# A change to a kernel

A Trainium2 kernel in raw Bass. Each change is traced through the code before it is run; then its result is given, and at the end why.

## The inputs

From the reference program:

~~~python
D_MODEL = 1024
BATCH = 1
SEQ = 256
DEPTH = 1
DEC_BATCH = 1
DEC_SEQ = 64
PAST_LEN = 256
CHUNK = 64
EPS = 1e-6
MLSTM_HEADS = 4
MLSTM_HEAD_DIM = D_MODEL // MLSTM_HEADS
MLSTM_WIDTH = MLSTM_HEADS * MLSTM_HEAD_DIM
CONV_W = 4
GMLP_GROUPS = 4
GMLP_WIDTH = D_MODEL
GMLP_GROUP_DIM = GMLP_WIDTH // GMLP_GROUPS
GMLP_CHUNK = 128
N_MEM = 256
MEM_HEADS = 4
MEM_HEAD_DIM = D_MODEL // MEM_HEADS
MEM_WIDTH = MEM_HEADS * MEM_HEAD_DIM
N_BRANCH = 3
N_GROUPS = 4
EXPERTS_PER_GROUP = 8
N_EXPERTS = N_GROUPS * EXPERTS_PER_GROUP
TOP_K = 2
D_EXPERT = 256
IN_COLS = 4 * MLSTM_WIDTH + 2 * MLSTM_HEADS + 2 * GMLP_WIDTH + MEM_WIDTH + N_BRANCH * D_MODEL
kernel_name = "hybrid_mlstm_gmlp_memattn_hmoe_step"
~~~

The reference program's inputs, by name, type and shape:

~~~text
x_prompt: float32 [1, 256, 1024]
x_sample: float32 [1, 64, 1024]
mem_prompt: float32 [1, 256, 1024]
cache_mem_k: float32 [1, 1, 256, 4, 256]
cache_mem_v: float32 [1, 1, 256, 4, 256]
state_mlstm_C: float32 [1, 1, 4, 256, 256]
state_mlstm_n: float32 [1, 1, 4, 256]
state_mlstm_m: float32 [1, 1, 4]
state_mlstm_conv: float32 [1, 1, 3, 2048]
norm_mix_g: float32 [1, 1024]
w_in: float32 [1, 1024, 10248]
mlstm_i_b: float32 [1, 4]
mlstm_f_b: float32 [1, 4]
mlstm_conv_w: float32 [1, 4, 2048]
mlstm_conv_b: float32 [1, 2048]
mlstm_norm_g: float32 [1, 1024]
gmlp_norm_g: float32 [1, 1024]
gmlp_norm_b: float32 [1, 1024]
gmlp_w_s: float32 [1, 4, 128, 128]
gmlp_b_s: float32 [1, 4, 128]
mem_norm_g: float32 [1, 1024]
w_mem_k: float32 [1, 1024, 1024]
w_mem_v: float32 [1, 1024, 1024]
w_br_mlstm: float32 [1, 1024, 1024]
w_br_gmlp: float32 [1, 1024, 1024]
w_br_mem: float32 [1, 1024, 1024]
w_out: float32 [1, 1024, 1024]
norm_moe_g: float32 [1, 1024]
w_router_group: float32 [1, 1024, 4]
b_router_group: float32 [1, 4]
w_router_expert: float32 [1, 1024, 32]
b_router_expert: float32 [1, 32]
w_exp_gate: float32 [1, 32, 1024, 256]
w_exp_up: float32 [1, 32, 1024, 256]
w_exp_down: float32 [1, 32, 256, 1024]
norm_final_g: float32 [1024]
~~~

## The kernel

This version passes the check below. Parts that the changes do not touch are left out, as marked.

~~~python
import numpy as np
from contextlib import ExitStack
import concourse.bass as bass
from concourse import mybir
FP32 = mybir.dt.float32
FP32R = mybir.dt.float32r
I32 = mybir.dt.int32
U32 = mybir.dt.uint32
ALU = mybir.AluOpType
ACT = mybir.ActivationFunctionType
AX = mybir.AxisListType
D = 1024
KC = D // 128
TP, TS = 256, 64
T = TP + TS
TILES = [(0, 128), (128, 128), (256, 64)]
H, HD = 4, 256
CW = 4
NMEM = 256
G, EPG, DE = 4, 8, 256
E = G * EPG
GW = EPG + 2
EPS = 1e-6
QSCALE = HD ** -0.5
RING = 2
UW = 2048
# ... lines 27 to 32 left out
NS = 7
# ... lines 34 to 40 left out
AT = {what: u for u, what in enumerate(STREAM)}
# ... lines 42 to 45 left out
P_MIX, P_MEM, P_MOE, P_HN, P_CW, P_CB, P_ALL = 0, 8, 16, 24, 32, 96, 112
def make_steps():
    units, steps = [], []
    def step(kind, *args, ring="ms", eng="D", **kw):
        steps.append(dict(kind=kind, args=args, ring=ring, eng=eng, **kw))
    def unit(*what):
# ... lines 52 to 65 stand in the diff
            n = unit(name, col + u * 512, kh)
            for i in range(tiles):
                step(kind, u, kh, i, ring="pj", eng=engs[i], unit=n, last=i == tiles - 1, held=kh == 0, of=(kind, u, 0, i) if kh else None)
                after(u, kh, i)
    for kind in ("memk", "memv"):
        for u in range(2):
            wide(kind, "w_" + kind[:3] + "_" + kind[3], 0, u, 2, "AA", lambda u, kh, i: early.pop(0)())
    step("paramsync", ring=None, eng=None)
    for u in range(4):
        n = unit("w_in", MQ0 + u * 256)
        for c in (2 * u, 2 * u + 1):
            step("mq", c, ring="pj", eng="A", unit=n, last=c % 2 == 1)
# ... lines 78 to 165 left out
_by_name = {}
# ... lines 167 to 180 left out
def build_kernel(nc, ins, outs):
    I, O = ins, outs
    ctx = ExitStack()
    with ctx:
        def sb(name, shape, dt=FP32):
            return ctx.enter_context(nc.sbuf_tensor(name, shape, dt))
        def sem(name):
            return ctx.enter_context(nc.semaphore(name))
# ... lines 189 to 218 left out
        mn_r = rounded("mn_r", BR0, 2, KC, NMEM)
        br_r = rounded("br_r", BR0, 2, KC, T)
        RING0 = region(RING * UW)
        ringw = at(RING0, RING, UW)
        SP0 = region(2 * 2 * UW)
        unit_r = [rounded(f"unit_r{k}", SP0 + k * 2 * UW, 2, UW) for k in range(2)]
# ... lines 225 to 229 left out
        mem_tm = at(Q0, 2, D)
        xnT = at(Q0 + 2 * D, KC, T)
        mnT = at(Q0 + 2 * D + KC * T, KC, NMEM)
# ... lines 233 to 246 left out
        memk = take(2, D)
# ... lines 248 to 253 left out
        prows = at(B0 + 2 * D, 128)
# ... lines 255 to 310 left out
        before = sb("before", [128, 128])
# ... lines 312 to 355 left out
        pj = ctx.enter_context(nc.psum_tensor("pj", [128, 4, 512], FP32))
        ms = ctx.enter_context(nc.psum_tensor("ms", [128, 4, 512], FP32))
        BANKS = {"pj": pj, "ms": ms, "hx": ms}
        s_x, s_mem, s_par, s_par2, s_par3, s_ws = sem("x_loaded"), [sem("mem_loaded0"), sem("mem_loaded1")], sem("gate_params_loaded"), sem("rows_loaded"), sem("late_params_loaded"), sem("ws_loaded")
        s_const = sem("constants")
        s_gains, s_wifz, s_cvz = sem("gains_loaded"), sem("gate_weights_cleared"), sem("conv_cleared")
# ... lines 362 to 367 left out
        ready = {"pj": sem("pj_ready"), "ms": sem("ms_ready"), "hx": sem("hx_ready")}
        freed = {(r, e): sem(f"{r}_evacuated_{e}") for r in ("pj", "ms", "hx") for e in "AD"}
        unit_full = [sem(f"unit_full{i}") for i in range(RING)]
        dchain = sem("dve_chain")
        achain = sem("act_chain")
        s_g1, s_g2, s_g3, s_g4 = sem("gates_abs"), sem("gates_log"), sem("gates_rows"), sem("gates_exp")
# ... lines 374 to 391 left out
        s_nfg, s_gpk = sem("nf_g_loaded"), sem("moe_gain_loaded")
        s_lgx, s_lge, s_route, s_pone = sem("router_arg"), sem("router_exp"), sem("routed"), sem("expert_weights_split")
# ... lines 394 to 401 stand in the diff
        m_full = [sem(f"expert_unit_full{i}") for i in range(NS)]
        m_hi, m_lo, m_used = sem("unit_high"), sem("unit_rest"), sem("unit_used")
# ... lines 404 to 415 left out
        NPJ, NMS = len(_ring_steps["pj"]), len(_ring_steps["ms"])
        def done(*name):
            s = _by_name[name]
# ... lines 419 to 423 left out
            return m_full[u % NS], 32 * (u // NS + 1) + 32 * len(range(u % NS, NU, NS)) * lv
        def bank_of(s):
# ... lines 426 to 438 stand in the diff
                    if u == 0:
                        sp.wait_ge(*done("br", 0, 7))
                    elif u == 1:
                        sp.wait_ge(*done("gate", 1, 7))
                    elif u == 2:
                        sp.wait_ge(*done("br", 1, 7))
                        sp.wait_ge(s_gvout, 16)
                    elif u == 4:
                        for j, i in enumerate(RES_ORDER[3]):
                            t0, n = TILES[i]
                            sp.wait_ge(*done("res", 3, i))
                            sp.dma_start(x_rows[t0:t0 + n, :], x_tm[0:n, i, :]).then_inc(s_rows, 16)
                        sp.wait_ge(ready["pj"], NPJ)
                    elif u == 5:
                        sp.wait_ge(u_lo, len(UNITS))
                    elif u == 6:
                        sp.wait_ge(s_logits, 1)
                elif u < NS:
                    sp.wait_ge(m_used, NU * (lv - 1) + range(u, NU, NS)[-1] + 1)
                else:
                    sp.wait_ge(m_used, NU * lv + u - NS + 1)
                dst = raw_w[u % NS]
                if part == "D":
                    for k in range(2):
                        sp.dma_start(dst[:, k * D:(k + 1) * D], I["w_exp_down"][0, x, k * 128:(k + 1) * 128, :]).then_inc(m_full[u % NS], 16)
                else:
                    k0 = 0 if part == "A" else 4
                    for j, name in enumerate(("w_exp_gate", "w_exp_up")):
# ... lines 467 to 477 stand in the diff
                w = 512 if part else 256
                r0 = part[0] * 512 if part else 0
                src = I[name][0, r0:r0 + UW // w * 128, col:col + w].rearrange("(k p) n -> p k n", p=128)
                sp.dma_start(ringw[:, n % RING, :].rearrange("p (k n) -> p k n", n=w), src).then_inc(unit_full[n % RING], 16)
# ... lines 482 to 487 left out
            sp.wait_ge(s_more, 1)
            need = sp.value_load(more[0:1, 0:1], min_val=0, max_val=LEVELS - 1)
            with sp.If(need >= 1):
                with sp.Fori(1, LEVELS) as lv:
                    with sp.If(need >= lv):
# ... lines 493 to 495 left out
        def _(pe):
            mm, tr = nc.tensor.matmul, nc.tensor.transpose
# ... lines 498 to 504 left out
            PARTS = ((0, 0), (0, 1), (1, 0))
# ... lines 506 to 518 left out
            for s in STEPS:
                kind, a = s["kind"], s["args"]
                if kind == "logits":
# ... lines 522 to 525 left out
                    for i, (t0, n) in enumerate(TILES):
                        last = mm(ms[0:n, 3, i * 64:i * 64 + G + E], hnT[:, c, t0:t0 + n], wr[:, c, :], start=c + i == 0, stop=c == KC - 1, skip_group_check=True)
# ... lines 528 to 537 left out
                elif s["ring"] == "hx":
                    for e in "AD":
                        pe.wait_ge(freed["ms", e], _seen["ms", e])
# ... lines 541 to 547 stand in the diff
                    c = a[-1]
                    src = xn_r
                    if kind == "mq":
                        pe.wait_ge(s_xnl, 3)
                    if kind == "br":
                        src = u_r if a[0] == 1 else br_r
# ... lines 554 to 558 left out
                            pe.wait_ge(s_ul, 8)
                    last = project_parts(s, 128, T, lambda k, p, q: (w[:, p, k, (c % 2) * 128:(c % 2) * 128 + 128], src[:, q, k, :]))
                elif kind in ("memk", "memv"):
# ... lines 562 to 574 stand in the diff
                    if i == 2:
                        pe.wait_ge(s_pair, 2 if kind == "v" else 4)
                        x_s = pair_v if kind == "v" else pair_gv
                        last = project_half(s, 128, kh, 2, lambda k, m: (x_s[:, 4 * kh + k, :, :], w[:, m, k, :]))
                    else:
                        last = project_half(s, n, kh, 3, lambda k, m: (xn_r[:, PARTS[m][0], 4 * kh + k, t0:t0 + n], w[:, PARTS[m][1], k, :]))
                elif kind == "res":
                    t0, n = TILES[a[1]]
# ... lines 583 to 585 left out
                    else:
                        for k in range(KC):
                            if a == (0, 0):
                                pe.wait_ge(s_mixl, k + 1)
                            for m, (p, q) in enumerate(PARTS):
                                last = mm(b[0:n, 0:256], mix_r[:, p, k, t0:t0 + n], w[:, q, k, :], start=k + m == 0, stop=k == KC - 1 and m == 2)
                elif kind == "xT":
                    i, half = a
                    n = TILES[i][1]
                    pe.wait_ge(s_xs, i + 1)
                    for j in range(4):
# ... lines 597 to 603 stand in the diff
                    pe.wait_ge(s_const, 1)
                    pe.wait_ge(s_gains, 32)
                    last = tr(b[:, 0:16], prows[0:16, :], ident[0:16, 0:16])
                elif kind == "params":
                    pe.wait_ge(s_par2, 16 * 4)
                    last = tr(b[:, 0:P_ALL], prows[0:P_ALL, :], ident[0:P_ALL, 0:P_ALL])
                elif kind == "state":
                    pe.wait_ge(s_srows, 32)
                    last = tr(b[:, 0:56], srows[0:56, :], ident[0:56, 0:56])
                elif kind == "gates":
                    pe.wait_ge(s_par, 16 * 5)
                    pe.wait_ge(*done("xT", 2, 1))
# ... lines 616 to 626 left out
                elif kind == "ka":
                    h, which = a
                    if which == 0:
                        pe.wait_ge(*done("memk", h // 2, 1, 1))
                    else:
                        pe.wait_ge(s_cachek[h % 2], 16 * (h // 2 + 1))
                    for dk in range(2):
                        for j in range(2):
                            src = memk[:, j, h * HD + dk * 128:h * HD + dk * 128 + 128] if which == 0 else cmk[:, h % 2, j, dk * 128:dk * 128 + 128]
# ... lines 636 to 714 left out
                elif kind == "sp":
# ... lines 716 to 719 left out
                    for i, (t0, n) in enumerate(TILES):
                        last = mm(b[:, t0:t0 + n], gv_tm[:, i, c * 128:c * 128 + 128], wsT[:, g, 0:n], start=True, stop=True)
                elif kind == "hnT":
                    c, = a
                    for i in RES_ORDER[c // 2]:
                        t0, n = TILES[i]
                        pe.wait_ge(*done("res", c // 2, i))
                        last = tr(b[:, t0:t0 + n], x_tm[0:n, i, c * 128:(c + 1) * 128], ident[0:n, 0:n])
                elif kind == "ranks":
                    pe.wait_ge(s_route, 1)
                    ohc = ohg.rearrange("p i g -> p (i g)")
                    mm(b[:, 0:3 * G], before[:, :], ohc, start=True, stop=False)
                    mm(b[:, G:3 * G], ones128[:, :], ohc[:, 0:2 * G], start=False, stop=False)
                    last = mm(b[:, 2 * G:3 * G], ones128[:, :], ohc[:, 0:G], start=False, stop=True)
                elif kind == "totals":
# ... lines 735 to 741 stand in the diff
                    keep_busy(2)
            def slot_tokens(lv):
                until(pe, m_xgl, 2 * G * lv)
                if isinstance(lv, int):
                    pe.wait_ge(s_tokid, 1)
                for g in range(G):
                    pe.wait_ge(m_onehot, G * lv + g + 1)
                    b = pj[:, 0, :] if g else ms[:, 3, :]
                    for i in range(3):
                        last = mm(b[:, 2 * g:2 * g + 2], og[:, i, g, :], tokid[:, i, :], start=i == 0, stop=i == 2)
# ... lines 752 to 768 left out
            def slot_weights(lv):
                pe.wait_ge(s_pone, 1)
                until(pe, m_htl, E * lv)
                for g in range(G):
                    for part in range(2):
                        for i in range(3):
                            cs = slice(g * GW, (g + 1) * GW)
# ... lines 776 to 778 left out
            def gate_up(lv, x, part):
                u, g = AT[x, part], x // EPG
                k0 = 0
                if part == "A":
                    until(pe, m_hid, E * lv + x - 1)
                else:
                    k0 = 4
# ... lines 786 to 793 left out
                for j, (k, xp, wp) in enumerate(order):
                    if x % EPG == 0 and j < 8 and wp == 0:
                        pe.wait_ge(m_xgh, KC * (G * lv + g) + k0 + k + 1)
# ... lines 797 to 859 left out
        def _(act):
            af = nc.scalar.activation
            chained = [0]
            def link(ins):
# ... lines 864 to 869 stand in the diff
            act.dma_start(prows[P_CB:P_CB + 16, :], I["mlstm_conv_b"][0, :].rearrange("(c p) -> c p", p=128)).then_inc(s_par2, 16)
            act.dma_start(srows[0:48, :], I["state_mlstm_conv"][0, 0].rearrange("j (c p) -> (j c) p", p=128)).then_inc(s_srows, 16)
            act.dma_start(gpk[:, :], I["norm_moe_g"][0, :].rearrange("(p k) -> p k", k=KC)).then_inc(s_gpk, 16)
            act.dma_start(srows[48:56, :], I["state_mlstm_n"][0, 0].rearrange("h (c p) -> (h c) p", p=128)).then_inc(s_srows, 16)
            act.wait_ge(s_init, 1)
            af(sd[:, 23:24], var[:, 23:24], ACT.Sqrt)
            def unit_first_part(n):
                act.wait_ge(unit_full[n % RING], 16 * (n // RING + 1))
                if n - RING in _half_units:
                    act.wait_ge(u_half, _half_units.index(n - RING) + 1)
# ... lines 880 to 888 stand in the diff
                act.wait_ge(*loaded(lv, u))
                af(w_r[u % NS][:, 0, :], raw_w[u % NS], ACT.Copy).then_inc(m_hi, 1)
# ... lines 891 to 898 left out
            for s in STEPS:
                kind, a = s["kind"], s["args"]
                mine = s["ring"] and s["eng"] == "A" and not s.get("held")
                if mine:
                    b, free = bank_of(s), freed[s["ring"], "A"]
# ... lines 904 to 914 stand in the diff
                        af(xs_tm[0:n, i, :], x_tm[0:n, i, :], ACT.Square, accum_out=ssx[0:n, i:i + 1]).then_inc(s_ss, 1)
                    act.wait_ge(s_var, 2)
                    af(sd[:, 0:3], var[:, 0:3], ACT.Sqrt).then_inc(s_sd, 1)
                elif kind == "xT" and a[1] == 1:
                    i = a[0]
                    t0, n = TILES[i]
                    act.wait_ge(*done("xT", i, 1))
                    af(xn_r[:, 0, :, t0:t0 + n], xnT[:, :, t0:t0 + n], ACT.Copy).then_inc(s_xnh, 1)
# ... lines 923 to 936 stand in the diff
                    af(rows[0:H, R_AB, :], rows[0:H, R_EX, :], ACT.Ln, bias=1.0).then_inc(s_g2, 1)
                elif kind == "gates_exp":
# ... lines 939 to 949 left out
                elif kind in ("memk", "memv") and mine:
                    u, _, i = a
                    dst = memk if kind == "memk" else memv
                    if kind == "memk" and (u, i) == (0, 0):
                        act.wait_ge(s_rsm, 1)
                    af(dst[:, i, u * 512:u * 512 + 512], b[:, 0:512], ACT.Copy, scale=rs[:, 3 + i:4 + i]).then_inc(free, 1)
                elif kind == "mq":
                    af(mqT[:, a[0], :], b[:, 0:T], ACT.Copy, scale=QSCALE).then_inc(free, 1)
# ... lines 958 to 966 left out
                elif kind == "av":
                    h, which = a
                    t0, n = (0, TP) if which == 0 else (TP, TS)
                    act.wait_ge(ready["ms"], s["at"] + 1)
                    af(br_r[:, 0, 2 * h:2 * h + 2, t0:t0 + n], bank_of(s)[:, 0:2 * n].rearrange("p (a t) -> p a t", t=n), ACT.Copy).then_inc(s_avh, 1)
# ... lines 972 to 992 left out
                elif kind == "v" and a[1] == 1:
                    u, _, i = a
                    n = TILES[i][1]
                    if i == 2:
                        act.wait_ge(ready["pj"], s["at"] + 1)
                    af(v_tm[0:n, i, 2 * u:2 * u + 2, 0:HD], bank_of(s)[0:n, :].rearrange("p (a d) -> p a d", d=HD), ACT.Copy).then_inc(s_top if i == 2 else free, 1)
                elif kind == "cvT":
                    af(cvs[:, a[0], :], b[0:48, 0:128], ACT.Copy).then_inc(free, 1)
                elif kind == "nT":
                    af(nrow[:, :], b[0:4 * H, 0:128], ACT.Copy).then_inc(free, 1)
# ... lines 1003 to 1011 left out
                elif kind == "c1" and a[1] == 0:
# ... lines 1013 to 1016 left out
                    af(c1p[:, dk, 0:HD + 1], b[:, 0:HD + 1], ACT.Copy).then_inc(free, 1)
# ... lines 1018 to 1023 left out
                elif kind == "heads_done":
# ... lines 1025 to 1028 left out
                    act.dma_start(gn_g, I["gmlp_norm_g"][0, :].partition_broadcast(128)).then_inc(s_gng, 16)
                    act.dma_start(gn_b, I["gmlp_norm_b"][0, :].partition_broadcast(128)).then_inc(s_gng, 16)
                elif kind == "gv" and a[1] == 1:
# ... lines 1032 to 1034 left out
                    if i == 2:
                        act.wait_ge(ready["pj"], s["at"] + 1)
                        af(g_, bank_of(s)[0:n, :], ACT.Copy).then_inc(s_top, 1)
# ... lines 1038 to 1043 left out
                elif kind == "hT" and a[1] == 1:
# ... lines 1045 to 1049 left out
                    af(br_r[:, 0, :, t0:t0 + n], oT[:, :, t0:t0 + n], ACT.Copy).then_inc(s_hTh, 1)
                elif kind == "sp":
# ... lines 1052 to 1057 left out
                    af(u_r[:, 0, c, :], uT[:, c, :], ACT.Copy).then_inc(s_uh, 1)
                elif kind == "br" and a[0] == 1:
                    c = a[1]
                    if c == 0:
                        act.wait_ge(*done("br", 0, 7))
                        act.wait_ge(*done("sp", 7))
                        act.dma_start(nf_g, I["norm_final_g"].partition_broadcast(128)).then_inc(s_nfg, 16)
                    act.wait_ge(s_mix, 16 + c + 1)
                    af(mix_r[:, 0, c, :], mixT[:, c, :], ACT.Copy).then_inc(s_mixh, 1)
# ... lines 1067 to 1087 left out
                elif kind == "hnT" and a[0] % 2 == 0:
                    c, = a
                    af(hnT[:, c, :], b[:, 0:T], ACT.Copy, scale=prT[:, P_MOE + c:P_MOE + c + 1]).then_inc(free, 1)
# ... lines 1091 to 1102 left out
            def slot_x_high(lv, g):
# ... lines 1104 to 1108 left out
                for half in range(2):
                    act.wait_ge(m_rowT, 2 * (G * lv + g) + half + 1)
                    for j in range(4):
                        k = 4 * half + j
                        af(xg[g % 2][:, k, 0, :], banks[:, 2 + half, j * SLOTS:(j + 1) * SLOTS], ACT.Copy, scale=gpk[:, k:k + 1]).then_inc(m_xgh, 1)
            def silu_gate(lv, x):
# ... lines 1115 to 1118 left out
                af(sgh[:, x % 2, :], pj[:, x % 2, 0:DE], ACT.Silu, scale=comb[:, x // EPG, EPG:EPG + 1]).then_inc(m_silu, 1)
            def hidden_high(lv, x):
# ... lines 1121 to 1123 left out
                af(hidT[:, x % 2, 0, :, :].rearrange("p a b -> p (a b)"), ms[:, x % 2, 0:DE], ACT.Copy).then_inc(m_hth, 1)
# ... lines 1125 to 1133 left out
            def level(lv):
# ... lines 1135 to 1161 left out
                af(y_, y_, ACT.Copy, scale=rs[:, G - 1:G]).then_inc(m_yfin, 1)
# ... lines 1163 to 1171 left out
        def _(dve):
# ... lines 1173 to 1178 left out
            def refine(k, c0, c1, signal=None):
# ... lines 1180 to 1187 left out
                else:
                    last.then_inc(signal, 1)
# ... lines 1190 to 1215 left out
            def slot_index(lv, k):
# ... lines 1217 to 1219 left out
                else:
                    v.tensor_copy(slot_token[:, 1:G], pj[:, 0, 0:2 * G].rearrange("p (g a) -> p g a", a=2)[:, 1:G, 0]).then_inc(m_index, 1)
            def output_rows():
                v.tensor_scalar(slot_out[:, 0:1], ms[:, 3, 1:2], float(NO_ROW), None, ALU.add).then_inc(m_outrow, 1)
                v.tensor_scalar(slot_out[:, 1:G], pj[:, 0, 0:2 * G].rearrange("p (g a) -> p g a", a=2)[:, 1:G, 1], float(NO_ROW), None, ALU.add).then_inc(m_outrow, 1)
            def slot_x_rest(lv, g):
                if g == 0 and isinstance(lv, int):
                    dve.wait_ge(s_gpk, 16)
                banks = pj if g == 0 else ms
                for half in range(2):
                    dve.wait_ge(m_xgh, KC * (G * lv + g) + 4 * half + 4)
                    for j in range(4):
                        k = 4 * half + j
                        ins = v.scalar_tensor_tensor(xg[g % 2][:, k, 1, :], banks[:, 2 + half, j * SLOTS:(j + 1) * SLOTS], gpk[:, k:k + 1], xg[g % 2][:, k, 0, :],
                                                     ALU.mult, ALU.subtract)
                    ins.then_inc(m_xgl, 1)
            def unit_second_part(n):
                dve.wait_ge(u_hi, n + 1)
                v.tensor_tensor(unit_r[n % RING][:, 1, :], ringw[:, n % RING, :], unit_r[n % RING][:, 0, :], ALU.subtract).then_inc(u_lo, 1)
# ... lines 1239 to 1244 stand in the diff
            def conv(c):
                dve.wait_ge(*done("qk", c))
                link(v.tensor_copy(raw[:, c % 4, SRAW:SRAW + CW - 1], stT[:, 0:48].rearrange("p (j c) -> p c j", c=16)[:, c, :]))
                r, o = raw[:, c % 4, :], cvb[:, c % 2, :]
                for j in range(CW - 1):
                    ins = v.scalar_tensor_tensor(o, r[:, j:j + CONVW], prT[:, P_CW + 16 * j + c:P_CW + 16 * j + c + 1], o, ALU.mult, ALU.add)
# ... lines 1251 to 1253 left out
            def heads_rest(i):
                t0, n = TILES[i]
                rest(br_r[:, 1, :, t0:t0 + n], oT[:, :, t0:t0 + n], br_r[:, 0, :, t0:t0 + n], s_hTh, i + 1, s_hTl)
            for s in STEPS:
                kind, a = s["kind"], s["args"]
                mine = s["ring"] and s["eng"] == "D" and not s.get("held")
                if (mine and kind != "router") or kind == "sc":
                    b, free = bank_of(s), freed[s["ring"], "D"]
                    dve.wait_ge(ready[s["ring"]], s["at"] + 1)
                if kind == "memnorm":
                    dve.wait_ge(s_ss, 2)
# ... lines 1265 to 1271 stand in the diff
                    v.tensor_copy(nt[:, 22:23], var[:, 0:1]).then_inc(s_var, 1)
                    refine(2, 0, 3)
                    for i, (t0, n) in enumerate(TILES):
                        v.tensor_scalar(xs_tm[0:n, i, :], x_tm[0:n, i, :], rs[0:n, i:i + 1], None, ALU.mult).then_inc(s_xs, 1)
                elif kind in ("xT", "memT"):
                    i, half = a
                    n = TILES[i][1]
                    dst, t0, p0 = {"xT": (xnT, TILES[i][0], P_MIX), "memT": (mnT, i * 128, P_MEM)}[kind]
# ... lines 1280 to 1290 stand in the diff
                elif kind == "params":
                    v.tensor_copy(prT[:, 16:P_ALL], b[:, 16:P_ALL]).then_inc(free, 1)
                    dve.wait_ge(*done("params"))
                elif kind == "state":
                    v.tensor_copy(stT[:, :], b[:, 0:56]).then_inc(free, 1)
                    dve.wait_ge(*done("state"))
                elif kind == "gates":
                    v.tensor_scalar(rows[0:H, R_IG, :], b[0:H, 0:T], ib[:, 0:1], None, ALU.add)
                    v.tensor_copy(rows[0:H, R_F, :], b[32:32 + H, 0:T]).then_inc(free, 1)
                    dve.wait_ge(*done("gates"))
                    link(v.tensor_scalar(rows[0:H, R_F, :], rows[0:H, R_F, :], fb[:, 0:1], None, ALU.add))
                    v.scalar_tensor_tensor(rows[0:H, R_AB, :], rows[0:H, R_F, :], -1.0, rows[0:H, R_F, :], ALU.mult, ALU.max).then_inc(s_g1, 1)
                elif kind == "xrest":
                    j, = a
                    t0, n = TILES[j]
# ... lines 1306 to 1320 left out
                elif kind == "bc":
# ... lines 1322 to 1325 left out
                    v.tensor_scalar(wt[:, h, 0:256], r[:, 0:256], cols[:, 0, 0, h:h + 1], 0.0, ALU.add, ALU.min)
                    v.tensor_scalar(wt[:, h, 256:384], r[:, 128:256], cols[:, 1, 0, h:h + 1], 0.0, ALU.add, ALU.min)
                    v.tensor_scalar(wt[0:64, h, 384:WTW], r[0:64, TP:T], cols[0:64, 2, 0, h:h + 1], 0.0, ALU.add, ALU.min).then_inc(s_wbcin, 1)
# ... lines 1329 to 1335 stand in the diff
                    dve.wait_ge(s_cvz, 1)
                elif kind == "wsT":
                    v.tensor_copy(wsT[:, :, :].rearrange("p g t -> p (g t)"), b[:, :]).then_inc(free, 1)
# ... lines 1339 to 1368 left out
                elif kind == "attention_done":
# ... lines 1370 to 1373 left out
                    dve.wait_ge(*done("state"))
# ... lines 1375 to 1383 left out
                elif kind == "ss":
# ... lines 1385 to 1390 left out
                    for dk in range(2):
                        ins = v.tensor_tensor(qpT[:, h % 2, dk, :], qkT[:, 2 * h + dk, TP:T], wbc[:, h, 0:TS], ALU.mult)
# ... lines 1393 to 1420 left out
                elif kind == "hT":
# ... lines 1422 to 1427 left out
                    for j in range(4):
                        c = 4 * half + j
                        ins = v.scalar_tensor_tensor(oT[:, c, t0:t0 + n], b[:, j * 128:j * 128 + n], prT[:, P_HN + c:P_HN + c + 1], oT[:, c, t0:t0 + n], ALU.mult, ALU.mult)
# ... lines 1431 to 1456 left out
                elif kind == "sp":
# ... lines 1458 to 1468 left out
                    dve.wait_ge(*done("sp", c))
# ... lines 1470 to 1513 left out
                elif kind == "lgt":
                    dve.wait_ge(s_logits, 1)
                    for i, (t0, n) in enumerate(TILES):
                        ins = v.scalar_tensor_tensor(lg[0:n, i, :], ms[0:n, 3, i * 64:i * 64 + G + E], rs[0:n, 20 + i:21 + i], wrb[0:n, :], ALU.mult, ALU.add)
# ... lines 1518 to 1525 left out
                elif kind == "ranks":
                    ins = v.scalar_tensor_tensor(key, b[:, 0:3 * G].rearrange("p (i g) -> p i g", g=G), 1.0, ohg, ALU.add, ALU.mult)
# ... lines 1528 to 1534 left out
                    for i in range(3):
                        ins = v.tensor_tensor(masked[:, i, :, :], lg[:, i, G:].rearrange("p (g e) -> p g e", e=EPG), ohg[:, i, :].unsqueeze(2).to_broadcast([128, G, EPG]), ALU.mult)
# ... lines 1537 to 1544 left out
                elif kind == "totals":
# ... lines 1546 to 1558 left out
                    for k in range(2):
                        ins = v.tensor_tensor(one[k], iota[:, 0:E].unsqueeze(1).to_broadcast([128, 3, E]), eid[:, :, k:k + 1].to_broadcast([128, 3, E]), ALU.is_equal)
# ... lines 1561 to 1568 left out
                    for k in range(2):
                        ins = v.tensor_tensor(pone[k], one[k], pw[:, :, k:k + 1].to_broadcast([128, 3, E]), ALU.mult)
                    link(ins)
                    wide = weights.rearrange("p i (g e) -> p i g e", e=GW)
                    for i in range(3):
                        v.tensor_copy(wide[:, i, :, EPG:GW], rs[:, 20 + i:21 + i].unsqueeze(2).to_broadcast([128, G, 2]))
                        ins = v.tensor_tensor(wide[:, i, :, 0:EPG], pone[0][:, i, :].rearrange("p (g e) -> p g e", e=EPG), pone[1][:, i, :].rearrange("p (g e) -> p g e", e=EPG), ALU.add)
# ... lines 1576 to 1582 left out
            def hidden(lv, x):
                dve.wait_ge(m_silu, E * lv + x + 1)
                until(dve, m_ht, E * lv + x - 1)
                v.scalar_tensor_tensor(hid[:, x % 2, :], pj[:, x % 2, DE:2 * DE], comb[:, x // EPG, x % EPG:x % EPG + 1], sgh[:, x % 2, :], ALU.mult, ALU.mult).then_inc(m_hid, 1)
# ... lines 1587 to 1590 left out
            def y_add(lv, g, half):
# ... lines 1592 to 1596 left out
                v.tensor_tensor(x_, x_, pj[:, 2 + half, :], ALU.add).then_inc(m_yadd, 1)
            def level(lv):
# ... lines 1599 to 1630 left out
                for half in range(2):
                    cs = slice(half * 512, half * 512 + 512)
                    dve.wait_ge(m_gss, 2 * (G * lv + G - 1) + half + 1)
                    v.tensor_tensor(y_[:, cs], y_[:, cs], nf_g[:, cs], ALU.mult).then_inc(m_ygain, 1)
# ... lines 1635 to 1656 left out
        def _(pool):
# ... lines 1658 to 1675 left out
            def pair_samples(dst, x_r):
                for part in range(2):
                    g.tensor_copy(dst[:, :, part, :], x_r[:, part, :, TP:T]).then_inc(s_pair, 1)
            def load_cache_k(h):
                pool.dma_start(cmk[:, h % 2, :, :], I["cache_mem_k"][0, 0, :, h, :].rearrange("(j p) d -> p j d", p=128)).then_inc(s_cachek[h % 2], 16)
            def load_cache_v(h):
                pool.dma_start(cmv[:, h % 2, :, :], I["cache_mem_v"][0, 0, :, h, :].rearrange("(j p) d -> p j d", p=128)).then_inc(s_cachev[h % 2], 16)
            def load_state(h):
                pool.dma_start(C0[:, h % 2, :, 0:HD], I["state_mlstm_C"][0, 0, h].rearrange("(k p) e -> p k e", p=128)).then_inc(s_c0[h % 2], 16)
            g.memset(wif, 0.0).then_inc(s_wifz, 1)
            pool.wait_ge(s_wifz, 1)
            for c0, col in ((0, I0), (32, F0)):
                pool.dma_start(wif[:, :, c0:c0 + H], I["w_in"][0, :, col:col + H].rearrange("(k p) n -> p k n", p=128)).then_inc(s_par, 16)
            pool.dma_start(ib[:, :], I["mlstm_i_b"][0, :].rearrange("(h a) -> h a", a=1)).then_inc(s_par, 16)
            pool.dma_start(fb[:, :], I["mlstm_f_b"][0, :].rearrange("(h a) -> h a", a=1)).then_inc(s_par, 16)
# ... lines 1691 to 1701 left out
            for s in STEPS:
# ... lines 1703 to 1752 left out
                elif kind == "c1" and a[2] == 1:
                    h, seq, _ = a
                    pool.wait_ge(*done("c1", h, seq, 1))
                    C, src, out = ((O["mlstm_C_prompt"], c1p, s_c1out), (O["mlstm_C_sample"], c1s, s_s1out))[seq]
# ... lines 1757 to 1815 left out
def kernel(**inputs):
# ... lines 1817 to 1820 left out
    for name in INS:
        a = np.ascontiguousarray(inputs[name])
        arrays["in_" + name] = a
        ins[name] = nc.dram_tensor("in_" + name, a.shape, mybir.dt.from_np(a.dtype), kind="ExternalInput").ap()
    for name, shape in OUTS:
        outs[name] = nc.dram_tensor("out_" + name, shape, FP32, kind="ExternalOutput").ap()
# ... lines 1827 to 1830 left out
~~~

## The check

Each version is built for the chip and then run in the instruction-level simulator with its race detector on. The run must end, and the outputs must be finite and agree with the reference within bounds. A version can fail by a data race, a semaphore race, a deadlock, NaN or inf, wrong values, a read of memory that it has not written, or a refusal by the build. The simulator fills memory that was never written with NaN and refuses most reads of bytes that still belong to an earlier tile.

## Change 1, to the kernel above

~~~diff
--- before.py
+++ after.py
@@ -52,14 +52,12 @@
         units.append(what)
         return len(units) - 1
     step("gains")
-    for half in range(2):
-        for i in range(2):
-            step("memT", i, half)
-    step("memnorm", ring=None, eng=None)
+    step("memT", 0, 0)
+    step("memT", 1, 0)
     xT = lambda i: lambda: (step("xT", i, 0), step("xT", i, 1))
     x_rest = lambda i: lambda: step("xrest", i, ring=None, eng=None)
-    early = [lambda: None, lambda: step("xnorm", ring=None, eng=None), lambda: step("params"), lambda: step("state"),
-             xT(0), xT(1), xT(2), lambda: None, lambda: step("gates"), lambda: (step("gates_log", ring=None, eng=None), x_rest(0)()), x_rest(1), x_rest(2),
+    early = [lambda: (step("memT", 0, 1), step("memT", 1, 1)), lambda: step("memnorm", ring=None, eng=None), lambda: step("xnorm", ring=None, eng=None), lambda: step("params"), lambda: step("state"),
+             xT(0), xT(1), xT(2), lambda: step("gates"), lambda: (step("gates_log", ring=None, eng=None), x_rest(0)()), x_rest(1), x_rest(2),
              lambda: step("gates_scan", ring=None, eng=None), lambda: step("gates_exp", ring=None, eng=None), lambda: step("wsT"), lambda: step("cols")]
     def wide(kind, name, col, u, tiles, engs, after):
         for kh in range(2):
@@ -394,8 +392,8 @@
         s_tokid, s_rows = sem("token_numbers"), sem("x_rows_written")
         s_logits, s_lgT, s_more = sem("logits_summed"), sem("logits_scaled"), sem("levels_counted")
         u_hi, u_lo, u_half = sem("dense_unit_high"), sem("dense_unit_rest"), sem("half_unit_used")
-        u0_full = sem("first_unit_half_full")
-        u0_hi, u0_lo = sem("first_unit_half_high"), sem("first_unit_half_rest")
+        h_full = [sem("first_half_full0"), sem("first_half_full1")]
+        h_hi, h_lo = [sem("first_half_high0"), sem("first_half_high1")], [sem("first_half_rest0"), sem("first_half_rest1")]
         s_xnh, s_xnl, s_mnh, s_mnl = sem("xn_high"), sem("xn_rest"), sem("mn_high"), sem("mn_rest")
         s_avh, s_hTh, s_hTl = sem("attention_high"), sem("heads_high"), sem("heads_rest")
         s_uh, s_ul, s_mixh, s_mixl = sem("u_high"), sem("u_rest"), sem("mixture_high"), sem("mixture_rest")
@@ -426,13 +424,20 @@
             return BANKS[s["ring"]][:, s["at"] % NBANK[s["ring"]], :]
         @block.sync
         def _(sp):
-            for r0, name in ((P_MIX, "norm_mix_g"), (P_MEM, "mem_norm_g")):
-                sp.dma_start(prows[r0:r0 + 8, :], I[name][0, :].rearrange("(c p) -> c p", p=128)).then_inc(s_gains, 16)
+            def memory_half(i, half):
+                cs = slice(half * 512, half * 512 + 512)
+                sp.dma_start(mem_tm[:, i, cs], I["mem_prompt"][0, i * 128:(i + 1) * 128, cs]).then_inc(s_mem[i], 16)
+            def unit_quarters(n, half):
+                src = I["w_mem_k"][0, n * 512 + half * 256:n * 512 + half * 256 + 256, 0:512].rearrange("(k p) n -> p k n", p=128)
+                dst = ringw[:, n, half * (UW // 2):(half + 1) * (UW // 2)].rearrange("p (k n) -> p k n", n=512)
+                sp.dma_start(dst, src).then_inc(unit_full[n] if half else h_full[n], 16)
             for i in range(2):
-                sp.dma_start(mem_tm[:, i, :], I["mem_prompt"][0, i * 128:(i + 1) * 128, :]).then_inc(s_mem[i], 16)
-                src = I["w_mem_k"][0, i * (D // 4):(i + 1) * (D // 4), 0:512].rearrange("(k p) n -> p k n", p=128)
-                dst = ringw[:, 0, i * (UW // 2):(i + 1) * (UW // 2)].rearrange("p (k n) -> p k n", n=512)
-                sp.dma_start(dst, src).then_inc(unit_full[0] if i else u0_full, 16)
+                memory_half(i, 0)
+                unit_quarters(0, i)
+            for i in range(2):
+                memory_half(i, 1)
+            for i in range(2):
+                unit_quarters(1, i)
             def load_unit(lv, u):
                 x, part = STREAM[u]
                 if isinstance(lv, int) and u < NS:
@@ -467,11 +472,11 @@
                         src = I[name][0, x].rearrange("(p k) n -> p k n", k=KC)[:, k0:k0 + 4, :]
                         sp.dma_start(dst[:, j * D:(j + 1) * D].rearrange("p (k n) -> p k n", n=DE), src).then_inc(m_full[u % NS], 16)
             for n, (name, col, *part) in enumerate(UNITS):
-                if n == RING:
-                    for i, (t0, rows_) in enumerate(TILES):
+                if n in (RING, RING + 1):
+                    for i, (t0, rows_) in tuple(enumerate(TILES))[0 if n == RING else 1:1 if n == RING else 3]:
                         src = I["x_prompt"][0, t0:t0 + rows_, :] if i < 2 else I["x_sample"][0, :, :]
                         sp.dma_start(x_tm[0:rows_, i, :], src).then_inc(s_x, 16)
-                if n == 0:
+                if n < RING:
                     continue
                 if n >= RING:
                     sp.wait_ge(u_lo, n - RING + 1)
@@ -541,7 +546,7 @@
                 b = bank_of(s)
                 if s["ring"] == "pj":
                     n = s["unit"]
-                    if n:
+                    if n >= 2:
                         pe.wait_ge(u_lo, n + 1)
                     w = unit_r[n % RING][:, :, :].rearrange("p a (k n) -> p a k n", n=512 if "held" in s else 256)
                 if kind in ("mq", "qk", "o", "u", "gate", "br"):
@@ -562,13 +567,24 @@
                     u, kh, i = a
                     if n < 2:
                         pe.wait_ge(s_mnl, 2 * kh + i + 1)
-                    if n == 0:
-                        pe.wait_ge(u0_lo, 1)
-                    for k in range(4):
-                        if n == 0 and k == 2:
-                            pe.wait_ge(u_lo, 1)
-                        for m, (p, q) in enumerate(PARTS):
-                            last = mm(b[:, 0:512], mn_r[:, p, 4 * kh + k, i * 128:i * 128 + 128], w[:, q, k, :], start=kh + k + m == 0, stop=kh == 1 and k == 3 and m == 2)
+                    def memory_part(tile, ks):
+                        bank = bank_of(_by_name[kind, u, kh, tile])
+                        for k in ks:
+                            for m, (p, q) in enumerate(PARTS):
+                                last = mm(bank[:, 0:512], mn_r[:, p, 4 * kh + k, tile * 128:tile * 128 + 128], w[:, q, k, :], start=kh + k + m == 0, stop=kh == 1 and k == 3 and m == 2)
+                        return last
+                    if n < 2 and i == 0:
+                        pe.wait_ge(h_lo[n], 1)
+                        last = memory_part(0, (0, 1))
+                    elif n < 2:
+                        memory_part(1, (0, 1))
+                        pe.wait_ge(u_lo, n + 1)
+                        last = memory_part(0, (2, 3))
+                        if kh:
+                            last.then_inc(ready["pj"], 1)
+                        last = memory_part(1, (2, 3))
+                    else:
+                        last = memory_part(i, range(4))
                 elif kind in ("v", "gv"):
                     u, kh, i = a
                     t0, n = TILES[i]
@@ -597,7 +613,7 @@
                         last = tr(b[:, j * 128:j * 128 + n], xs_tm[0:n, i, (4 * half + j) * 128:(4 * half + j + 1) * 128], ident[0:n, 0:n])
                 elif kind == "memT":
                     i, half = a
-                    pe.wait_ge(s_mem[i], 16)
+                    pe.wait_ge(s_mem[i], 16 * half + 16)
                     for j in range(4):
                         last = tr(b[:, j * 128:j * 128 + 128], mem_tm[:, i, (4 * half + j) * 128:(4 * half + j + 1) * 128], ident[:, :])
                 elif kind == "gains":
@@ -735,7 +751,8 @@
                     for i in range(3):
                         last = mm(b[:, 0:G], ones128[:, :], ohg[:, i, :], start=i == 0, stop=i == 2)
                 if not s.get("held"):
-                    last.then_inc(ready[s["ring"]], 1)
+                    if (kind, a) != ("memk", (0, 1, 0)):
+                        last.then_inc(ready[s["ring"]], 1)
                 elif s["last"]:
                     last.then_inc(u_half, 1)
                 if kind == "totals":
@@ -864,6 +881,8 @@
                 chained[0] += 1
                 ins.then_inc(achain, 1)
                 act.wait_ge(achain, chained[0])
+            for r0, name in ((P_MEM, "mem_norm_g"), (P_MIX, "norm_mix_g")):
+                act.dma_start(prows[r0:r0 + 8, :], I[name][0, :].rearrange("(c p) -> c p", p=128)).then_inc(s_gains, 16)
             for r0, name in ((P_MOE, "norm_moe_g"), (P_HN, "mlstm_norm_g")):
                 act.dma_start(prows[r0:r0 + 8, :], I[name][0, :].rearrange("(c p) -> c p", p=128)).then_inc(s_par2, 16)
             act.dma_start(prows[P_CW:P_CW + 64, :], I["mlstm_conv_w"][0].rearrange("j (c p) -> (j c) p", p=128)).then_inc(s_par2, 16)
@@ -880,9 +899,10 @@
                 elif n >= RING:
                     act.wait_ge(ready["pj"], _last_use[n - RING] + 1)
                 af(unit_r[n % RING][:, 0, :], ringw[:, n % RING, :], ACT.Copy).then_inc(u_hi, 1)
-            def first_unit_high(half, signal):
+            def half_high(n, half):
                 cs = slice(half * (UW // 2), half * (UW // 2) + UW // 2)
-                af(unit_r[0][:, 0, cs], ringw[:, 0, cs], ACT.Copy).then_inc(signal, 1)
+                act.wait_ge(unit_full[n] if half else h_full[n], 16)
+                af(unit_r[n][:, 0, cs], ringw[:, n, cs], ACT.Copy).then_inc(u_hi if half else h_hi[n], 1)
             def memory_squares(i):
                 af(xs_tm[:, i, :], mem_tm[:, i, :], ACT.Square, accum_out=ssx[:, 3 + i:4 + i]).then_inc(s_ss, 1)
             def unit_high(lv, u):
@@ -904,11 +924,10 @@
                     act.wait_ge(ready[s["ring"]], s["at"] + 1)
                 if kind == "memnorm":
                     for i in range(2):
-                        act.wait_ge(s_mem[i], 16)
+                        act.wait_ge(s_mem[i], 32)
                         memory_squares(i)
                     act.wait_ge(s_var, 1)
                     af(sd[:, 3:5], var[:, 3:5], ACT.Sqrt).then_inc(s_sd, 1)
-                    unit_first_part(1)
                 elif kind == "xnorm":
                     act.wait_ge(s_x, 48)
                     for i, (t0, n) in enumerate(TILES):
@@ -923,14 +942,14 @@
                 elif kind == "memT":
                     i, half = a
                     ks, ts = slice(4 * half, 4 * half + 4), slice(i * 128, i * 128 + 128)
+                    if half and not i:
+                        half_high(1, 0)
                     act.wait_ge(*done("memT", i, half))
                     af(mn_r[:, 0, ks, ts], mnT[:, ks, ts], ACT.Copy).then_inc(s_mnh, 1)
-                    if (i, half) == (0, 0):
-                        act.wait_ge(u0_full, 16)
-                        first_unit_high(0, u0_hi)
-                    elif (i, half) == (1, 0):
-                        act.wait_ge(unit_full[0], 16)
-                        first_unit_high(1, u_hi)
+                    if not half:
+                        half_high(0, i)
+                    elif not i:
+                        half_high(1, 1)
                 elif kind == "gates_log":
                     act.wait_ge(s_g1, 1)
                     link(af(rows[0:H, R_EX, :], rows[0:H, R_AB, :], ACT.Exp, scale=-1.0))
@@ -1239,6 +1258,12 @@
             def rest(dst, x, high, count, value, signal):
                 dve.wait_ge(count, value)
                 v.tensor_tensor(dst, x, high, ALU.subtract).then_inc(signal, 1)
+            def memory_rest(i, half):
+                ks, ts = slice(4 * half, 4 * half + 4), slice(i * 128, i * 128 + 128)
+                rest(mn_r[:, 1, ks, ts], mnT[:, ks, ts], mn_r[:, 0, ks, ts], s_mnh, 2 * half + i + 1, s_mnl)
+            def half_rest(n, half):
+                cs = slice(half * (UW // 2), (half + 1) * (UW // 2))
+                rest(unit_r[n][:, 1, cs], ringw[:, n, cs], unit_r[n][:, 0, cs], u_hi if half else h_hi[n], n + 1 if half else 1, u_lo if half else h_lo[n])
             def unit_rest(lv, u):
                 dve.wait_ge(m_hi, NU * lv + u + 1)
                 v.tensor_tensor(w_r[u % NS][:, 1, :], raw_w[u % NS], w_r[u % NS][:, 0, :], ALU.subtract).then_inc(m_lo, 1)
@@ -1265,7 +1290,6 @@
                     link(v.tensor_scalar(var[:, 3:5], ssx[:, 3:5], 1.0 / D, EPS, ALU.mult, ALU.add))
                     v.tensor_copy(nt[:, 22:23], var[:, 3:4]).then_inc(s_var, 1)
                     refine(1, 3, 5, s_rsm)
-                    unit_second_part(1)
                 elif kind == "xnorm":
                     dve.wait_ge(s_ss, 5)
                     link(v.tensor_scalar(var[:, 0:3], ssx[:, 0:3], 1.0 / D, EPS, ALU.mult, ALU.add))
@@ -1280,11 +1304,15 @@
                     gain = prT[:, p0 + 4 * half:p0 + 4 * half + 4].unsqueeze(2).to_broadcast([128, 4, n])
                     v.tensor_tensor(dst[:, 4 * half:4 * half + 4, t0:t0 + n], b.rearrange("p (a t) -> p a t", t=128)[:, :, 0:n], gain, ALU.mult).then_inc(free, 1)
                     if kind == "memT":
-                        k0, h0 = slice(4 * half, 4 * half + 4), slice(i * (UW // 2), (i + 1) * (UW // 2))
-                        ts = slice(t0, t0 + 128)
-                        rest(mn_r[:, 1, k0, ts], mnT[:, k0, ts], mn_r[:, 0, k0, ts], s_mnh, 2 * half + i + 1, s_mnl)
-                        if half == 0:
-                            rest(unit_r[0][:, 1, h0], ringw[:, 0, h0], unit_r[0][:, 0, h0], u_hi if i else u0_hi, 1, u_lo if i else u0_lo)
+                        if half:
+                            half_rest(1, i)
+                            memory_rest(i, 1)
+                        elif i:
+                            half_rest(0, 0)
+                            memory_rest(1, 0)
+                            half_rest(0, 1)
+                        else:
+                            memory_rest(0, 0)
                 elif kind == "gains":
                     v.tensor_copy(prT[:, 0:16], b[:, 0:16]).then_inc(free, 1)
                     dve.wait_ge(*done("gains"))
@@ -1329,7 +1357,7 @@
                     v.tensor_scalar(wbc[:, h, 0:TS], r[:, T:T + TS], QSCALE, None, ALU.mult)
                     v.tensor_copy(wbc[:, h, TS:TS + 1], r[:, T + TS:T + TS + 1])
                 elif kind == "paramsync":
-                    dve.wait_ge(s_mnl, 3)
+                    dve.wait_ge(s_mnl, 4)
                     for k in range(4):
                         v.memset(raw[:, k, 0:CW - 1], 0.0)
                     v.memset(cvb, 0.0).then_inc(s_cvz, 1)
~~~

### Trace

1. The hunks in order.
   - Steps: only `memT(0,0)` and `memT(1,0)` stay before `wide`. The two second halves, then `memnorm`, move into `early`; a `lambda: None` before `gates` goes.
   - Semaphores: `u0_full/u0_hi/u0_lo` become pairs `h_full/h_hi/h_lo`.
   - SP start: gains loads leave. `mem_tm` is loaded in column halves on `s_mem[i]`; units 0 and 1 in halves on `h_full[n]`, then `unit_full[n]`.
   - SP unit loop: x loads split over n = 2 and 3; units 0 and 1 are skipped.
   - PE: unit wait from n >= 2; memk products interleaved over two banks; `memT` waits `16 * half + 16`; one `ready` increment moves.
   - ACT: gains DMAs added; `half_high`; `memnorm` waits 32.
   - DVE: `memory_rest`, `half_rest`; `paramsync` waits 4.

2. Does `early` still match its pops? memk and memv give 2 x 2 x 2 x 2 = 16 calls. The new list holds the paired memT entry, `memnorm`, `xnorm`, `params`, `state`, three xT, `gates`, `gates_log`, two x_rest, `gates_scan`, `gates_exp`, `wsT`, `cols`: 16. The counts match.

3. The new step order is gains, memT00, memT10, memk(0,0,0), memT01, memT11, memk(0,0,1), memnorm, memk(0,1,0), xnorm, memk(0,1,1). `s_mnh` rises on ACT in the order 00, 10, 01, 11, giving 1, 2, 3, 4, which equals `2 * half + i + 1`. DVE raises `s_mnl` in the same order, so PE's `2 * kh + i + 1` names the right block each time, and `paramsync`'s 4 is reached.

4. Semaphores: three names are removed and six added, so three more are taken. The full total cannot be formed because lines are left out.

5. SP issue order is mem(0, half 0), unit 0 first half, mem(1, half 0), unit 0 second half, mem(0, half 1), mem(1, half 1), unit 1 halves. No wait stands anywhere among them. `memory_half` ends in `.then_inc(s_mem[i], 16)` for both halves, so `s_mem[0]` gets +16 from the columns 0:512 load and +16 from the columns 512:1024 load, both possibly in flight together.

6. The reader is `pe.wait_ge(s_mem[i], 16 * half + 16)`. For `memT(0,0)` this is 16, after which PE transposes `mem_tm[:, 0, 0:512]`. Can 16 be reached without the first load being complete? The Trainium skill on DMA says that a DMA's increment comes as separate +1 writes from the participating engines, and that two DMAs in flight on one semaphore can let a wait pass early, since the later one's engine completions fill the count. These are 128-partition copies, so 16 engines each. For example, 15 engines of the first and one of the second give 16 with 8 partitions of the first half stale.

7. Could an order close that question? Both loads are on SP's queue. The same page says completion is not FIFO per issuing engine and that placing DMAs on one queue does not order them. Between mem(0, half 0) and mem(0, half 1) SP executes only `dma_start`s. PE also waits for `s_gains` 32 earlier, in `gains`, but that concerns the ACT-issued loads. Nothing withholds the second increment until PE has passed its wait for 16. The wait can be met by different increments, and so can the one for `memT(1,0)`.

8. The contrast within the diff is telling: unit halves use `unit_full[n] if half else h_full[n]`, two semaphores, so waits for 16 there each have one producer. The old `mem_tm` load was one DMA per `s_mem[i]`, so 16 was its whole count. Waits for totals, `s_mem[i]` 32 in `memnorm`, `memT` half 1 and `s_gains` 32, are sound.

9. Unit halves: ACT does `half_high(0,0)`, `half_high(0,1)`, `half_high(1,0)`, `half_high(1,1)`, the last two around memT01. `u_hi` is 1 after unit 0 and 2 after unit 1, agreeing with `n + 1`. DVE's `half_rest(1,0)` waits `h_hi[1]` 1 and `half_rest(1,1)` waits `u_hi` 2; `u_lo` goes to 1, then 2. No cycle: ACT's `half_high(1,0)` waits only for a DMA that depends on nothing.

10. x loads: at n = 2 the slice is [0:1], at n = 3 [1:3], so `s_x` reaches 48. The n = 2 unit load waits `u_lo` 1 and n = 3 waits 2; both come from memT work that depends on neither load. ACT's wait for 48 in `xnorm` is therefore reachable.

11. PE products: memk(0,0,0) waits `h_lo[0]` and does tile 0, k 0-1. memk(0,0,1) does tile 1 k 0-1, waits `u_lo` 1, then k 2-3 of tiles 0 and 1. With kh = 1, `ready["pj"]` is incremented after tile 0's k 3 and again at the tail, in order; the tail increment is skipped for (0,1,0). ACT's evacuation waits `at + 1` are met once each tile is final. The two groups use the banks of two different steps, with start only at `kh + k + m == 0`, so neither clears the other where the banks differ. The bank numbering code is left out.

12. Gains on ACT's queue: `prows` rows 0-15 are guarded by the total 32 on `s_gains`. That closes.

13. Weighing: the unit, `ready` and `s_mnl` counts agree and no cycle appears. The one open fault is `s_mem[i]`: two unordered DMAs raise it and PE waits for the intermediate 16. That is a semaphore race on every schedule, met at the first `memT`; stale columns, were they read, would follow from it. The forecast is a report of a semaphore race.

Verdict before the run: it fails with a semaphore race (chance of passing: 9 in 100).

### Result

The version failed with a semaphore race.

~~~text
SemaphoreRace: PE (I-1020) waits for semaphore $101 mem_loaded0 >= 16, which can be met by SP (I-75) (incremented it to 16) and also by SP (I-79) (incremented it to 32): on hardware the wait may pass after either.
~~~

## Trying a fix

Steps 6 and 7 found it: PE (I-1020) is the wait of `memT(0,0)` for 16 on $101 `mem_loaded0`; SP (I-75) and SP (I-79) are its two column-half loads. `mem_loaded1` has the same slip. Second halves need another semaphore; one, waited at its total 32, suffices.

~~~diff
--- before.py
+++ after.py
@@ -393,4 +393,5 @@
         s_logits, s_lgT, s_more = sem("logits_summed"), sem("logits_scaled"), sem("levels_counted")
         u_hi, u_lo, u_half = sem("dense_unit_high"), sem("dense_unit_rest"), sem("half_unit_used")
+        s_mem2 = sem("mem_second_halves_loaded")
         h_full = [sem("first_half_full0"), sem("first_half_full1")]
         h_hi, h_lo = [sem("first_half_high0"), sem("first_half_high1")], [sem("first_half_rest0"), sem("first_half_rest1")]
@@ -427,5 +428,5 @@
             def memory_half(i, half):
                 cs = slice(half * 512, half * 512 + 512)
-                sp.dma_start(mem_tm[:, i, cs], I["mem_prompt"][0, i * 128:(i + 1) * 128, cs]).then_inc(s_mem[i], 16)
+                sp.dma_start(mem_tm[:, i, cs], I["mem_prompt"][0, i * 128:(i + 1) * 128, cs]).then_inc(s_mem2 if half else s_mem[i], 16)
             def unit_quarters(n, half):
                 src = I["w_mem_k"][0, n * 512 + half * 256:n * 512 + half * 256 + 256, 0:512].rearrange("(k p) n -> p k n", p=128)
@@ -614,5 +615,5 @@
                 elif kind == "memT":
                     i, half = a
-                    pe.wait_ge(s_mem[i], 16 * half + 16)
+                    pe.wait_ge(s_mem2 if half else s_mem[i], 32 if half else 16)
                     for j in range(4):
                         last = tr(b[:, j * 128:j * 128 + 128], mem_tm[:, i, (4 * half + j) * 128:(4 * half + j + 1) * 128], ident[:, :])
@@ -924,6 +925,7 @@
                     act.wait_ge(ready[s["ring"]], s["at"] + 1)
                 if kind == "memnorm":
+                    act.wait_ge(s_mem2, 32)
                     for i in range(2):
-                        act.wait_ge(s_mem[i], 32)
+                        act.wait_ge(s_mem[i], 16)
                         memory_squares(i)
                     act.wait_ge(s_var, 1)
~~~

Each `s_mem[i]` now has one producer and reaches 16; `s_mem2` gets two increments and is waited only at 32. ACT waits for all three before the squares. The loads wait for nothing, so no cycle arises. One more semaphore is taken, and the total rests on left-out lines. The interleaved `memk` groups and their moved `ready` increment may still hide a fault, but their printed counts agree. Chance of passing: 85 in 100.

The patched version passed the check.

The run confirms that the race is gone and that no other fault shows; the patched version was not run on a chip. The patch cures the fault but over-orders: `memT(0,1)` now also waits for tile 1's second load, an overlap given up that two semaphores would keep. The forecast's "ACT waits for all three before the squares" is false: `memory_squares(0)` comes before the wait on `s_mem[1]`. The fit of the semaphore total was rightly left open.

## Why change 1 failed

The rule comes from the message and the Trainium skill's DMA page: while two DMAs on one semaphore can be in flight together, only a wait for their full total names both, and a wait for part of it names neither. On a chip PE could transpose columns 0:512 with partitions still stale (not run here). In the starting kernel each `s_mem[i]` had one DMA, so 16 was its total.

The trace in hindsight. The forecast before the run was right, by the real cause. Steps 5 to 7 decided it, and they hold. Step 8's contrast with `h_full` and `unit_full` points to the repair: the first part gets a semaphore that the second does not raise. Step 11 left the bank numbering to left-out lines and step 4 the semaphore total; the passing run of the patched version, which keeps the bank numbering and takes one semaphore more, met no failure in either. The trace named no second fault.

To carry over. When one DMA load is split into two that can be in flight together, check that each wait for the first part's count is on a semaphore that the second part does not raise; a wait for the total alone may share one.
